# A change to a kernel

A Trainium2 kernel in Tile for eight cores. Each change is traced through the code before it is run; then its result is given, and at the end why.

## The inputs

From the reference program:

~~~python
D_MODEL = 1024
BATCH = 1
SEQ = 256
DEPTH = 2
D_FF = 2816
D_MIX = D_MODEL
POOL_CH = D_MIX // 2
POOL_WINDOWS = (2, 4, 8, 16)
POOL_GROUPS = len(POOL_WINDOWS)
POOL_GC = POOL_CH // POOL_GROUPS
CONV_CH = D_MIX - POOL_CH
CONV_WIDTH = 31
AB_IN = POOL_CH + 2 * CONV_CH
SGU_CH = D_MIX
SGU_HEADS = 8
SGU_HC = SGU_CH // SGU_HEADS
CHUNK = 128
N_EVEN = (DEPTH + 1) // 2
N_ODD = DEPTH // 2
EPS = 1e-6
kernel_name = "hybrid_pool_conv_sgu_macaron"
_drawn_inputs = setup_float32
def setup_float32(seed: int = 0) -> dict:
    key = jax.random.key(0)
    ks = iter(jax.random.split(key, 32))
    def nrm(shape, scale):
        return jax.random.normal(next(ks), shape, jnp.float32) * scale
    def gain(shape):
        return 1.0 + nrm(shape, 0.05)
    return {
        "x": nrm((BATCH, SEQ, D_MODEL), 1.0),
        "ffn1_norm": gain((DEPTH, D_MODEL)),
        "ffn1_w_in": nrm((DEPTH, D_MODEL, 2 * D_FF), D_MODEL ** -0.5),
        "ffn1_w_out": nrm((DEPTH, D_FF, D_MODEL), D_FF ** -0.5),
        "mix_norm": gain((DEPTH, D_MODEL)),
        "ffn2_norm": gain((DEPTH, D_MODEL)),
        "ffn2_w_in": nrm((DEPTH, D_MODEL, 2 * D_FF), D_MODEL ** -0.5),
        "ffn2_w_out": nrm((DEPTH, D_FF, D_MODEL), D_FF ** -0.5),
        "ab_w_in": nrm((N_EVEN, D_MODEL, AB_IN), D_MODEL ** -0.5),
        "pool_w": nrm((N_EVEN, POOL_GROUPS, POOL_GC, POOL_GC), POOL_GC ** -0.5),
        "pool_b": nrm((N_EVEN, POOL_GROUPS, POOL_GC), 0.02),
        "pool_scale": 0.5 + nrm((N_EVEN, POOL_CH), 0.05),
        "conv_w": nrm((N_EVEN, CONV_WIDTH, CONV_CH), CONV_WIDTH ** -0.5),
        "conv_b": nrm((N_EVEN, CONV_CH), 0.02),
        "conv_ln_g": gain((N_EVEN, CONV_CH)),
        "conv_ln_b": nrm((N_EVEN, CONV_CH), 0.02),
        "ab_w_out": nrm((N_EVEN, D_MIX, D_MODEL), D_MIX ** -0.5),
        "sgu_w_in": nrm((N_ODD, D_MODEL, 2 * SGU_CH), D_MODEL ** -0.5),
        "sgu_ln_g": gain((N_ODD, SGU_CH)),
        "sgu_ln_b": nrm((N_ODD, SGU_CH), 0.02),
        "sgu_w": nrm((N_ODD, SGU_HEADS, CHUNK, CHUNK), CHUNK ** -0.5),
        "sgu_b": 1.0 + nrm((N_ODD, SGU_HEADS, CHUNK), 0.05),
        "sgu_w_out": nrm((N_ODD, SGU_CH, D_MODEL), SGU_CH ** -0.5),
        "final_norm": gain((D_MODEL,)),
    }
def setup_float32(seed=0):
    import zlib
    import numpy as np
    out = dict(_drawn_inputs(seed))
    spreads = {}
    factors = {'pool_b': 7.805,
     'conv_b': 3.172,
     'conv_ln_b': 6.462,
     'sgu_ln_g': 3.727,
     'sgu_ln_b': 8.0,
     'sgu_b': 3.485}
    for name, (base, spread) in spreads.items():
        noise = np.random.default_rng([zlib.crc32(name.encode()), seed]).standard_normal(out[name].shape)
        drawn = base * np.exp(spread * noise) if base else spread * noise
        out[name] = __import__('jax').numpy.asarray(drawn.astype(out[name].dtype))
    for name, factor in factors.items():
        out[name] = (out[name] * factor).astype(out[name].dtype)
    return out
def setup_inputs():
    return {k: jnp.asarray(v).astype(jnp.bfloat16) for k, v in setup_float32(0).items()}
~~~

## The kernel

This version passes the check below. Lines that stand in the diff are not repeated here, as marked.

~~~python
import ml_dtypes
import numpy as np
import concourse.bass as bass
from concourse import mybir
EIGHT = ("core_a", "core_b", "hbm")
BF = mybir.dt.bfloat16
F32 = mybir.dt.float32
AF = mybir.ActivationFunctionType
OP = mybir.AluOpType
D, FF, FS = 1024, 2816, 352
MT = [128, 128, 96]
EPS = 1e-6
WINDOWS = (2, 4, 8, 16)
def input_shard_spec():
    return {
        "ffn1_w_out": (None, EIGHT, None),
        "ffn2_w_out": (None, EIGHT, None),
        "sgu_w": (None, EIGHT, None, None),
        "sgu_w_out": (None, EIGHT, None),
        "sgu_ln_g": (None, EIGHT),
        "sgu_ln_b": (None, EIGHT),
        "sgu_b": (None, EIGHT, None),
        "conv_w": (None, None, EIGHT),
        "conv_b": (None, EIGHT),
        "conv_ln_g": (None, EIGHT),
        "conv_ln_b": (None, EIGHT),
        "pool_w": (None, ("core_a", "core_b"), "hbm", None),
        "pool_b": (None, ("core_a", "core_b"), None),
        "pool_scale": (None, ("core_a", "core_b")),
    }
def band_matrices():
    t = np.arange(128)
    out = np.zeros((4, 128, 3, 128), np.float32)
    for g, w in enumerate(WINDOWS):
        for tt in range(128):
            lo = max(0, tt - w + 1)
            out[g, lo : tt + 1, 0, tt] = 1.0 / min(tt + 1, w)
            out[g, lo : tt + 1, 1, tt] = 1.0 / w
            for s in range(tt - w + 1, 0):
                out[g, 128 + s, 2, tt] = 1.0 / w
        out[g, t, 0, t] -= 1.0
        out[g, t, 1, t] -= 1.0
    return out.reshape(4 * 128, 384)
def kernel(tc, ins, outs):
    nc = tc.nc
    E = mybir.EngineType
    out = outs[0]
    groups = [list(range(8))]
    npbf = ml_dtypes.bfloat16
    sel_np = np.tile(np.eye(16, dtype=np.float32), (8, 1))
# ... lines 51 to 67 stand in the diff
                for n in range(2):
# ... lines 69 to 88 stand in the diff
        wab = P.tile([128, 8, 320], BF, name="wab")
        wabo_p = P.tile([128, D], BF, name="wabo_p")
        wabo_c = P.tile([64, D], BF, name="wabo_c")
        poolw = P.tile([64, 128], BF, name="poolw")
        wsg = P.tile([128, 8, 2, 128], BF, name="wsg")
        wsgo = P.tile([128, D], BF, name="wsgo")
        sgw = P.tile([128, 128], BF, name="sgw")
# ... lines 96 to 109 stand in the diff
            src = ffn_src(l)[0][k * 128:(k + 1) * 128, :].rearrange("p (g f) -> p g f", g=2)
            return dma(win[l][:, k, :, :], src[:, :, bass.ds(pid * FS, FS)])
        def load_wout(l, j):
            m = MT[j]
            return dma(wout[l][:m, j, :], ffn_src(l)[1][j * 128:j * 128 + m, :])
# ... lines 115 to 151 stand in the diff
                src = ins["sgu_w_in"][0].rearrange("(k p) (g f) -> p k g f", p=128, g=2)
                for k in range(8):
                    th.append(lambda k=k: dma(wsg[:, k, :, :], src[:, k, :, bass.ds(pid * 128, 128)]))
                th.append(lambda: dma(wsgo[:], ins["sgu_w_out"][0]))
                th.append(lambda: dma(sgw[:], ins["sgu_w"][0, 0]))
                th.append(lambda: dma(sgb_row[:], ins["sgu_b"][0]))
                th.append(lambda: dma(sgbb[:], ins["sgu_ln_b"][0, :].partition_broadcast(128)))
            else:
                for k in range(8):
                    th.append(lambda k=k: load_win(l, k))
                for j in range(3):
# ... lines 163 to 186 stand in the diff
        with tc.manual_schedule(engines={E.PE, E.DVE, E.Activation, E.Pool, E.SP}), \
                tc.collective(replica_groups=groups, shared_outs=shared, sems=n_cc) as cc:
            sem_i = [0]
            def next_sem():
                sem_i[0] += 1
                return cc.sems[sem_i[0] - 1]
            def a2a(dst, src):
                s = next_sem()
                inc = cc.remote_dma_broadcast_einops(
                    dst[:], src[:], remote_sem=s, rearrange="R (S p) f -> S (R p) f")
                cc.wait_inc(s, inc, acquire=[dst[:]])
            def allgather(dst, src, pat):
# ... lines 199 to 374 stand in the diff
                pt = psum("st", [128, 128], BF)
                nc.tensor.transpose(pt[:], msk[:], ident)
                nc.vector.tensor_copy(wT[:], pt[:])
                p2_ = psum("sel", [128, 128])
                nc.tensor.matmul(p2_[:], sgbb[:], wT[:], start=True, stop=False)
                nc.tensor.matmul(p2_[:], ones_row[:], sgb_row[:], start=False, stop=True)
                nc.vector.tensor_copy(tsg[:], p2_[:])
# ... lines 382 to 433 stand in the diff
                    return ab_slots(h)
# ... lines 435 to 471 stand in the diff
            final(1)
~~~

## The check

Each version is built for the chip and then run in the instruction-level simulator with its race detector on. The run must end, and the outputs must be finite and agree with the reference within bounds. A version can fail by a data race, a semaphore race, a deadlock, NaN or inf, wrong values, a read of memory that it has not written, or a refusal by the build. The simulator fills memory that was never written with NaN and refuses most reads of bytes that still belong to an earlier tile. Tile gives a tile its slot at its first write; tiles of one tag take their slots in the order in which the code first writes them, while other ready work may be reordered; a deadlock over slots is found when the kernel is built.

## Change 1, to the kernel above

~~~diff
--- before.py
+++ after.py
@@ -51,17 +51,14 @@
     st2_np = np.tile(np.eye(64, dtype=np.float32), (2, 1)) * 0.5
     eye_np = np.eye(128, dtype=np.float32)
     const_d = nc.inline_tensor(
-        np.concatenate([eye_np, sel_np, st2_np], axis=1).astype(npbf), name="k_consts")
+        np.concatenate([eye_np, sel_np, 0.5 * sel_np, st2_np], axis=1).astype(npbf), name="k_consts")
     band_d = nc.inline_tensor(band_matrices().astype(npbf), name="k_bands")
-    pid = nc.sync.partition_id()
+    eyef_d = nc.inline_tensor(eye_np, name="k_eyef")
     with tc.sbuf_pool(name="sb", bufs=1) as P, tc.sbuf_pool(name="wk", bufs=2) as W, \
             tc.psum_pool(name="ps", bufs=1) as PP:
-        def psum(tag, shape, dt=F32, bufs=1):
-            return PP.tile(shape, dt, tag=tag, name="ps_" + tag, bufs=bufs)
-        n_cc = 48
-        recv_a2a = {}
-        recv_ag = {}
-        recv_st = {}
+        def psum(tag, shape, dt=F32):
+            return PP.tile(shape, dt, tag=tag, name="ps_" + tag, bufs=2 if tag in "gu" else 1)
+        recv_a2a, recv_ag, recv_st, recv_rt, recv_rr = {}, {}, {}, {}, {}
         shared = []
         for h in range(2):
             for l in range(6):
@@ -69,20 +66,26 @@
                     recv_a2a[h, l, n] = P.tile([128, 512], BF, name=f"ra{h}{l}{n}")
                     shared.append(recv_a2a[h, l, n][:])
                 recv_ag[h, l] = P.tile([128, 128, 8], BF, name=f"rg{h}{l}")
-                shared.append(recv_ag[h, l][:])
+                recv_rt[h, l] = P.tile([128, 1], F32, name=f"rt{h}{l}")
+                shared += [recv_ag[h, l][:], recv_rt[h, l][:]]
+                if l < 5:
+                    recv_rr[h, l] = P.tile([128, 8, 16], F32, name=f"rr{h}{l}")
+                    shared.append(recv_rr[h, l][:])
             for m in range(2):
                 recv_st[h, m] = P.tile([128, 8, 6], F32, name=f"rs{h}{m}")
                 shared.append(recv_st[h, m][:])
+        n_cc = 68
         xt = [P.tile([128, D], BF, name=f"xt{h}") for h in range(2)]
         xown = P.tile([32, D], BF, name="xown")
-        consts = P.tile([128, 208], BF, name="consts")
+        consts = P.tile([128, 224], BF, name="consts")
         ident = consts[:, 0:128]
-        sel = consts[:, 128:144]
-        st2 = consts[:, 144:208]
-        prm = P.tile([80, 128], BF, name="prm")
+        sel = {1.0: consts[:, 128:144], 0.5: consts[:, 144:160]}
+        st2 = consts[:, 160:224]
+        eyef = P.tile([128, 128], F32, name="eyef")
+        prm0 = P.tile([56, 128], BF, name="prm0")
+        prm1 = P.tile([32, 128], BF, name="prm1")
         band = P.tile([128, 3, 128], BF, name="band")
-        win = {}
-        wout = {}
+        win, wout = {}, {}
         for l in (0, 2, 3, 5):
             win[l] = P.tile([128, 8, 2, FS], BF, name=f"win{l}")
             wout[l] = P.tile([128, 3, D], BF, name=f"wout{l}")
@@ -96,14 +99,24 @@
         sgb_row = P.tile([1, 128], BF, name="sgb_row")
         sgbb = P.tile([128, 128], BF, name="sgbb")
         convb_row = P.tile([1, 64], BF, name="convb_row")
-        ones = P.tile([128, 128], BF, name="ones")
+        ones_col = P.tile([128, 1], BF, name="ones_col")
         ones_row = P.tile([1, 128], BF, name="ones_row")
-        mhalf = P.tile([128, 16], F32, name="mhalf")
+        ones_f = P.tile([128, 128], F32, name="ones_f")
+        warm = P.tile([128, 512], BF, name="warm")
+        mhalf = P.tile([128, 1], F32, name="mhalf")
+        gvec = P.tile([128, 56], F32, name="gvec")
+        gv1 = P.tile([128, 32], F32, name="gv1")
+        pbh = P.tile([128, 1], F32, name="pbh")
+        gbuf = P.tile([128, 288], BF, name="gbuf")
+        cdiag = P.tile([128, 16, 64], BF, name="cdiag")
+        wT = P.tile([128, 128], BF, name="wT")
+        tsg = P.tile([128, 128], F32, name="tsg")
+        junk = P.tile([128, 1], F32, name="junk")
         SP = nc.sync
+        ACT = nc.scalar
         def ffn_src(l):
             i, nm = {0: (0, "ffn1"), 2: (0, "ffn2"), 3: (1, "ffn1"), 5: (1, "ffn2")}[l]
             return ins[nm + "_w_in"][i], ins[nm + "_w_out"][i]
-        pending = []
         def dma(o, i):
             return SP.dma_start(out=o, in_=i)
         def load_win(l, k):
@@ -115,37 +128,6 @@
         def load_wab(lo, hi, sec):
             src = ins["ab_w_in"][0].rearrange("(k p) f -> p k f", p=128)
             return dma(wab[:, :, lo:hi], src[:, :, bass.ds(pid * 64 + sec, 64)])
-        dma(xt[0][:], ins["x"][0, 0:128, :])
-        dma(consts[:], const_d[:, :])
-        dma(xt[1][:], ins["x"][0, 128:256, :])
-        nc.vector.memset(prm[:], 0.0)
-        for r, nm in ((0, "ffn1_norm"), (16, "mix_norm"), (32, "ffn2_norm")):
-            dma(prm[r:r + 16, :], ins[nm][:, :].rearrange("l (k p) -> (l k) p", p=128))
-        dma(prm[48:56, :], ins["final_norm"][:].rearrange("(k p) -> k p", p=128))
-        for k in range(8):
-            load_win(0, k)
-        for h in range(2):
-            dma(xown[h * 16:(h + 1) * 16, :], ins["x"][0, bass.ds(pid * 16 + h * 128, 16), :])
-        for j in range(3):
-            load_wout(0, j)
-        dma(prm[56:57, :], ins["pool_b"][0])
-        dma(prm[57:58, :], ins["pool_scale"][:, :])
-        dma(prm[58:59, 0:64], ins["conv_ln_g"][:, :])
-        dma(prm[59:60, 0:64], ins["conv_ln_b"][:, :])
-        dma(prm[60:61, :], ins["sgu_ln_g"][:, :])
-        dma(prm[61:62, :], ins["sgu_ln_b"][:, :])
-        dma(prm[64:79, :], ins["conv_w"][0, 0:30, :].rearrange("(j s) c -> j (s c)", s=2))
-        dma(prm[79:80, 0:64], ins["conv_w"][0, 30:31, :])
-        load_wab(0, 64, 512)
-        load_wab(64, 128, 512)
-        load_wab(128, 192, 1024)
-        load_wab(192, 256, 1024)
-        load_wab(256, 320, 0)
-        dma(band[:], band_d[bass.ds((pid // 2) * 128, 128), :].rearrange("p (m t) -> p m t", m=3))
-        dma(poolw[:], ins["pool_w"][0, 0])
-        dma(wabo_p[:], ins["ab_w_out"][0, bass.ds((pid // 2) * 128, 128), :])
-        dma(wabo_c[:], ins["ab_w_out"][0, bass.ds(pid * 64 + 512, 64), :])
-        dma(convb_row[:], ins["conv_b"][:, :])
         def loads_for(l):
             th = []
             if l == 4:
@@ -163,24 +145,14 @@
                     th.append(lambda j=j: load_wout(l, j))
             return th
         queue = loads_for(2) + loads_for(3) + loads_for(4) + loads_for(5)
-        def pump(ins_after, n):
+        def pump(after, n=1):
             for _ in range(n):
                 if queue:
                     d = queue.pop(0)()
                     tc.add_manual_dep(
-                        d.ins, ins_after.ins.name,
+                        d.ins, after.ins.name,
                         mybir.DependencyInfo(mybir.DependencyClass.Sync, mybir.DependencyReason.DATA),
                         reason="pace")
-        nc.vector.memset(ones[:], 1.0 / 1024.0)
-        nc.vector.memset(ones_row[:], 1.0)
-        nc.vector.memset(mhalf[:], -0.5)
-        gvec = P.tile([128, 80], F32, name="gvec")
-        gbuf = P.tile([128, 288], BF, name="gbuf")
-        nc.vector.memset(gbuf[:], 0.0)
-        cdiag = P.tile([128, 16, 64], BF, name="cdiag")
-        wT = P.tile([128, 128], BF, name="wT")
-        tsg = P.tile([128, 128], F32, name="tsg")
-        xres = {}
         def G(l):
             o = {0: 0, 1: 16, 2: 32, 3: 8, 4: 24, 5: 40, 6: 48}[l]
             return gvec[:, o:o + 8]
@@ -199,176 +171,304 @@
                 s = next_sem()
                 inc = cc.remote_dma_broadcast_einops(dst[:], src[:], remote_sem=s, repeat=pat)
                 cc.wait_inc(s, inc, acquire=[dst[:]])
-            def rsqrt(src, n, tagn):
-                r = W.tile([128, n], F32, name="rs" + tagn, tag="rs" + tagn)
-                nc.gpsimd.tensor_tensor(r[:], src, mhalf[:, 0:n], OP.pow)
+            def rsqrt(src, m, tagn):
+                r = W.tile([m, 1], F32, name="rs" + tagn, tag="rs" + tagn, bufs=4)
+                nc.gpsimd.tensor_tensor(r[:], src, mhalf[:m, :], OP.pow)
                 return r
-            xn = {}
-            def prm_setup():
-                pt = psum("sel", [128, 80], BF)
-                nc.tensor.transpose(pt[:], prm[:, :], ident[0:80, 0:80])
+            xn, xres, rrow, rtok = {}, {}, {}, {}
+            dma(xt[0][:], ins["x"][0, 0:128, :])
+            pid = SP.partition_id()
+            nc.vector.memset(warm[:], 0.0)
+            nc.vector.memset(mhalf[:], -0.5)
+            nc.vector.memset(ones_col[:], 1.0 / 1024.0)
+            nc.vector.memset(ones_row[:], 1.0)
+            nc.vector.memset(ones_f[:], 1.0)
+            nc.vector.memset(prm1[:], 0.0)
+            nc.vector.memset(gbuf[:], 0.0)
+            nc.vector.memset(junk[:], 0.0)
+            ACT.dma_start(out=consts[:], in_=const_d[:, :])
+            for r, nm in ((0, "ffn1_norm"), (16, "mix_norm"), (32, "ffn2_norm")):
+                ACT.dma_start(out=prm0[r:r + 16, :], in_=ins[nm][:, :].rearrange("l (k p) -> (l k) p", p=128))
+            ACT.dma_start(out=prm0[48:56, :], in_=ins["final_norm"][:].rearrange("(k p) -> k p", p=128))
+            ACT.activation(junk[:], mhalf[:], AF.Silu)
+            for k in range(4):
+                load_win(0, k)
+            dma(xt[1][:], ins["x"][0, 128:256, :])
+            for k in range(4, 8):
+                load_win(0, k)
+            dma(eyef[:], eyef_d[:, :])
+            for h in range(2):
+                dma(xown[h * 16:(h + 1) * 16, :], ins["x"][0, bass.ds(pid * 16 + h * 128, 16), :])
+            for j in range(3):
+                load_wout(0, j)
+            load_wab(0, 64, 512)
+            load_wab(64, 128, 512)
+            load_wab(128, 192, 1024)
+            load_wab(192, 256, 1024)
+            load_wab(256, 320, 0)
+            dma(prm1[0:1, :], ins["pool_b"][0])
+            dma(prm1[1:2, :], ins["pool_scale"][:, :])
+            dma(prm1[2:3, 0:64], ins["conv_ln_g"][:, :])
+            dma(prm1[3:4, 0:64], ins["conv_ln_b"][:, :])
+            dma(prm1[4:5, :], ins["sgu_ln_g"][:, :])
+            dma(prm1[16:31, :], ins["conv_w"][0, 0:30, :].rearrange("(j s) c -> j (s c)", s=2))
+            dma(prm1[31:32, 0:64], ins["conv_w"][0, 30:31, :])
+            dma(convb_row[:], ins["conv_b"][:, :])
+            dma(band[:], band_d[bass.ds((pid // 2) * 128, 128), :].rearrange("p (m t) -> p m t", m=3))
+            dma(poolw[:], ins["pool_w"][0, 0])
+            dma(wabo_p[:], ins["ab_w_out"][0, bass.ds((pid // 2) * 128, 128), :])
+            dma(wabo_c[:], ins["ab_w_out"][0, bass.ds(pid * 64 + 512, 64), :])
+            pw = psum("o0", [128, 512])
+            for _ in range(5):
+                nc.tensor.matmul(pw[:], warm[:, 0:128], warm[:], start=True, stop=True)
+            def prm_setup0():
+                pt = psum("g", [128, 56], BF)
+                nc.tensor.transpose(pt[:], prm0[:, :], ident[0:56, 0:56])
                 nc.vector.tensor_copy(gvec[:], pt[:])
+            def prm_setup1():
+                pt = psum("sel", [128, 32], BF)
+                nc.tensor.transpose(pt[:], prm1[:, :], ident[0:32, 0:32])
+                nc.vector.tensor_copy(gv1[:], pt[:])
+                nc.vector.tensor_scalar(pbh[:], gv1[:, 0:1], 0.5, None, OP.mult)
+                nc.vector.tensor_tensor(
+                    cdiag[:], st2.unsqueeze(1).to_broadcast([128, 16, 64]),
+                    gv1[:, 16:32].unsqueeze(2).to_broadcast([128, 16, 64]), OP.mult)
             def start(h):
+                xn[h, 0] = P.tile([128, 128, 8], BF, name=f"xn0{h}")
+                ss = W.tile([128, 1], F32, name="ss")
                 sq = W.tile([128, D], BF, name="sqs")
-                ss = W.tile([128, 1], F32, name="ss")
-                nc.scalar.activation(sq[:], xt[h][:], AF.Square, accum_out=ss[:])
+                ACT.activation(sq[:], xt[h][:], AF.Square, accum_out=ss[:])
+                pts = []
+                for n, tag in ((0, "sel"), (1, "st")):
+                    pt = psum(tag, [128, 4, 128], BF)
+                    pts.append(pt)
+                    for b in range(4):
+                        nc.tensor.transpose(pt[:, b, :], xt[h][:, (4 * n + b) * 128:(4 * n + b + 1) * 128], ident)
+                nc.vector.tensor_tensor(
+                    xn[h, 0][:, :, 0:4].rearrange("p t k -> p k t"), pts[0][:],
+                    G(0)[:, 0:4].unsqueeze(2).to_broadcast([128, 4, 128]), OP.mult)
+                for b in range(2):
+                    ACT.activation(xn[h, 0][:, :, 4 + b], pts[1][:, b, :], AF.Copy, scale=G(0)[:, 4 + b:5 + b])
+                nc.vector.tensor_tensor(
+                    xn[h, 0][:, :, 6:8].rearrange("p t k -> p k t"), pts[1][:, 2:4, :],
+                    G(0)[:, 6:8].unsqueeze(2).to_broadcast([128, 2, 128]), OP.mult)
                 ms = W.tile([128, 1], F32, name="ms1")
                 nc.vector.tensor_scalar(ms[:], ss[:], 1.0 / D, EPS, OP.mult, OP.add)
-                r = rsqrt(ms[:], 1, "1")
-                xs = W.tile([128, D], BF, name="xs")
-                nc.vector.tensor_scalar(xs[:], xt[h][:], r[:], None, OP.mult)
-                xn[h, 0] = P.tile([128, 128, 8], BF, name=f"xn0{h}")
-                for n in range(2):
-                    pt = psum(f"o{n}", [128, 4, 128], BF)
-                    for b in range(4):
-                        nc.tensor.transpose(pt[:, b, :], xs[:, (4 * n + b) * 128:(4 * n + b + 1) * 128], ident)
-                    if n == 0:
-                        nc.vector.tensor_tensor(
-                            xn[h, 0][:, :, 0:4].rearrange("p t k -> p k t"), pt[:],
-                            G(0)[:, 0:4].unsqueeze(2).to_broadcast([128, 4, 128]), OP.mult)
-                    else:
-                        for b in range(4):
-                            nc.scalar.activation(xn[h, 0][:, :, 4 + b], pt[:, b, :], AF.Copy,
-                                                 scale=G(0)[:, 4 + b:5 + b])
+                rtok[h, 0] = rsqrt(ms[:], 128, "1")
+            def start_row(h):
+                dg = W.tile([128, 128], F32, name="dg0")
+                nc.vector.tensor_scalar(dg[:], eyef[:], rtok[h, 0][:], None, OP.mult)
+                pr = psum("sel", [128, 128])
+                nc.tensor.matmul(pr[:], ones_f[:], dg[:], start=True, stop=True)
+                rrow[h, 0] = P.tile([128, 128], F32, name=f"rl{h}")
+                nc.vector.tensor_copy(rrow[h, 0][:], pr[:])
             def start_own():
-                pt = psum("sel", [128, 8, 32], BF)
+                pt = psum("st", [128, 8, 32], BF)
                 for b in range(8):
                     nc.tensor.transpose(pt[:, b, :], xown[:, b * 128:(b + 1) * 128], ident[0:32, 0:32])
                 for h in range(2):
                     xres[h] = P.tile([128, 8, 16], F32, name=f"xr{h}i")
                     nc.vector.tensor_copy(xres[h][:], pt[:, :, h * 16:(h + 1) * 16])
-            def out_mm(h, l, parts, scale):
-                last = None
-                for n in range(2):
+            def out_slots(h, l, parts, scaled):
+                def one(n):
+                    ps_ = parts()
                     po = psum(f"o{n}", [128, 512])
-                    for j, (lhs, rhs) in enumerate(parts):
-                        last = nc.tensor.matmul(po[:], lhs, rhs[:, n * 512:(n + 1) * 512],
-                                                start=j == 0, stop=j == len(parts) - 1)
+                    for j, (lhs, rhs) in enumerate(ps_):
+                        mm = nc.tensor.matmul(po[:], lhs, rhs[:, n * 512:(n + 1) * 512],
+                                              start=j == 0, stop=j == len(ps_) - 1)
                     sb = W.tile([128, 512], BF, name=f"part{h}{n}")
+                    sc = rtok[h, l][:] if scaled else 1.0
                     if n == 0:
-                        nc.scalar.activation(sb[:], po[:], AF.Copy, scale=scale)
+                        ACT.activation(sb[:], po[:], AF.Copy, scale=sc)
                     else:
-                        nc.vector.tensor_scalar(sb[:, 0:256], po[:, 0:256], scale, None, OP.mult)
-                        nc.scalar.activation(sb[:, 256:512], po[:, 256:512], AF.Copy, scale=scale)
+                        nc.vector.tensor_scalar(sb[:, 0:256], po[:, 0:256], sc, None, OP.mult)
+                        ACT.activation(sb[:, 256:512], po[:, 256:512], AF.Copy, scale=sc)
                     a2a(recv_a2a[h, l, n], sb)
-                pump(last, 5)
-            def p1(h, l):
-                pss = psum("sel", [128, 8, 16])
-                for b in range(8):
-                    nc.tensor.matmul(pss[:, b, :], recv_a2a[h, l, b // 4][:, (b % 4) * 128:(b % 4 + 1) * 128],
-                                     sel, start=True, stop=True)
-                xnew = P.tile([128, 8, 16], F32, name=f"xr{h}{l}")
-                nc.vector.tensor_tensor(xnew[:], xres[h][:], pss[:], OP.add)
-                xres[h] = xnew
-                sq = W.tile([128, 8, 16], BF, name="sq")
-                nc.scalar.activation(sq[:], xnew[:], AF.Square)
-                xg = W.tile([128, 8, 16], F32, name="xg")
-                nc.vector.tensor_tensor(xg[:], xnew[:], G(l + 1).unsqueeze(2).to_broadcast([128, 8, 16]), OP.mult)
-                return sq, xg
-            def p2(h, l, sq, xg):
-                pst = psum("st", [128, 16])
-                for b in range(8):
-                    nc.tensor.matmul(pst[:], ones[:], sq[:, b, :], start=b == 0, stop=b == 7)
-                ms = W.tile([128, 16], F32, name="ms")
-                nc.vector.tensor_scalar(ms[:], pst[:], EPS, None, OP.add)
-                r = rsqrt(ms[:], 16, "16")
-                xs = P.tile([128, 16, 8], BF, name=f"xsend{h}{l}")
-                nc.vector.tensor_tensor(xs[:].rearrange("p t k -> p k t"), xg[:],
-                                        r[:].unsqueeze(1).to_broadcast([128, 8, 16]), OP.mult)
-                dst = recv_ag[h, l]
-                allgather(dst, xs, "R p t k -> S p (R t) k")
-                xn[h, l + 1] = dst
-            def ffn_chunk(h, l, j, ht):
+                    pump(mm)
+                return [lambda: one(0), lambda: one(1)]
+            def back(h, l):
+                st = {}
+                sl = sel[1.0 if l in (1, 4) else 0.5]
+                def p1():
+                    pss = psum("sel", [128, 8, 16])
+                    for b in range(8):
+                        nc.tensor.matmul(pss[:, b, :], recv_a2a[h, l, b // 4][:, (b % 4) * 128:(b % 4 + 1) * 128],
+                                         sl, start=True, stop=True)
+                    xnew = P.tile([128, 8, 16], F32, name=f"xr{h}{l}")
+                    nc.vector.tensor_tensor(xnew[:], xres[h][:], pss[:], OP.add)
+                    xres[h] = xnew
+                    xs = P.tile([128, 16, 8], BF, name=f"xsend{h}{l}")
+                    nc.vector.tensor_tensor(xs[:].rearrange("p t k -> p k t"), xnew[:],
+                                            G(l + 1).unsqueeze(2).to_broadcast([128, 8, 16]), OP.mult)
+                    allgather(recv_ag[h, l], xs, "R p t k -> S p (R t) k")
+                    xn[h, l + 1] = recv_ag[h, l]
+                    sq = W.tile([128, 8, 16], BF, name="sq")
+                    ACT.activation(sq[:], xnew[:], AF.Square)
+                    st["sq"] = sq
+                def p2():
+                    pst = psum("st", [16, 1])
+                    for b in range(8):
+                        nc.tensor.matmul(pst[:], st["sq"][:, b, :], ones_col[:], start=b == 0, stop=b == 7)
+                    ms = W.tile([16, 1], F32, name="ms")
+                    nc.vector.tensor_scalar(ms[:], pst[:], EPS, None, OP.add)
+                    r = rsqrt(ms[:], 16, "16")
+                    allgather(recv_rt[h, l], r, "R p o -> S (R p) o")
+                    rtok[h, l + 1] = recv_rt[h, l]
+                    if l < 5:
+                        dg = W.tile([16, 16], F32, name="dg")
+                        nc.vector.tensor_scalar(dg[:], eyef[0:16, 0:16], r[:], None, OP.mult)
+                        st["dg"] = dg
+                def p3():
+                    if l == 5:
+                        return
+                    pr = psum("st", [128, 16])
+                    nc.tensor.matmul(pr[:], ones_f[0:16, :], st["dg"][:], start=True, stop=True)
+                    rs = P.tile([128, 16], F32, name=f"rsend{h}{l}")
+                    nc.vector.tensor_copy(rs[:], pr[:])
+                    allgather(recv_rr[h, l], rs, "R p t -> S p R t")
+                    rrow[h, l + 1] = recv_rr[h, l]
+                return [p1, p2, p3]
+            def row(h, l):
+                t = rrow[h, l]
+                return t[:] if l == 0 else t[:].rearrange("p r t -> p (r t)")
+            def glu_post1(h, l, j, pg):
                 m = MT[j]
-                x = xn[h, l]
-                pg = psum("g", [128, 128], bufs=2)
-                pu = psum("u", [128, 128], bufs=2)
-                for gi, pt in ((0, pg), (1, pu)):
-                    for k in range(8):
-                        nc.tensor.matmul(pt[:m, :], win[l][:, k, gi, j * 128:j * 128 + m], x[:, :, k],
-                                         start=k == 0, stop=k == 7)
-                s = W.tile([128, 128], BF, name="silu")
-                nc.scalar.activation(s[:m, :], pg[:m, :], AF.Silu)
+                t1 = W.tile([128, 128], F32, name="t1")
+                nc.vector.tensor_tensor(t1[:m, :], pg[:m, :], row(h, l)[:m], OP.mult)
+                s = W.tile([128, 128], BF, name="silu", bufs=3)
+                ACT.activation(s[:m, :], t1[:m, :], AF.Silu)
+                return s
+            def glu_post2(ht, j, s, pu):
+                m = MT[j]
                 nc.vector.tensor_tensor(ht[:m, j, :], s[:m, :], pu[:m, :], OP.mult)
             def ffn_slots(h, l):
                 ht = W.tile([128, 3, 128], BF, name=f"ht{h}")
-                return [lambda j=j: ffn_chunk(h, l, j, ht) for j in range(3)] + [
-                    lambda: out_mm(h, l, [(ht[:MT[j], j, :], wout[l][:MT[j], j, :]) for j in range(3)], 0.5)]
-            def back(h, l):
                 st = {}
-                def a():
-                    st["v"] = p1(h, l)
-                def b():
-                    p2(h, l, *st["v"])
-                return [a, b]
+                def mm8(j, gi, pt):
+                    m = MT[j]
+                    x = xn[h, l]
+                    for k in range(8):
+                        mm = nc.tensor.matmul(pt[:m, :], win[l][:, k, gi, j * 128:j * 128 + m], x[:, :, k],
+                                              start=k == 0, stop=k == 7)
+                    return mm
+                def gate(j):
+                    pg = psum("g", [128, 128])
+                    mm = mm8(j, 0, pg)
+                    st[j] = glu_post1(h, l, j, pg)
+                    pump(mm)
+                def up(j):
+                    pu = psum("u", [128, 128])
+                    mm = mm8(j, 1, pu)
+                    glu_post2(ht, j, st[j], pu)
+                    pump(mm)
+                def parts():
+                    return [(ht[:MT[j], j, :], wout[l][:MT[j], j, :]) for j in range(3)]
+                fr = []
+                for j in range(3):
+                    fr += [lambda j=j: gate(j), lambda j=j: up(j)]
+                return fr + out_slots(h, l, parts, True)
+            def ffn0_first():
+                h, l = 0, 0
+                ht = W.tile([128, 3, 128], BF, name=f"ht{h}")
+                tags = [("g", "u"), ("g", "u"), ("o0", "o1")]
+                pt = [[psum(t, [128, 128]) for t in tt] for tt in tags]
+                for k in range(8):
+                    for j in range(3):
+                        m = MT[j]
+                        for gi in range(2):
+                            nc.tensor.matmul(pt[j][gi][:m, :], win[l][:, k, gi, j * 128:j * 128 + m],
+                                             xn[h, l][:, :, k], start=k == 0, stop=k == 7)
+                start_row(0)
+                start(1)
+                for j in (2, 0, 1):
+                    s = glu_post1(h, l, j, pt[j][0])
+                    glu_post2(ht, j, s, pt[j][1])
+                def parts():
+                    return [(ht[:MT[j], j, :], wout[l][:MT[j], j, :]) for j in (2, 0, 1)]
+                for f in out_slots(h, l, parts, True):
+                    f()
             utok = {}
-            def ab_setup():
-                nc.vector.tensor_tensor(
-                    cdiag[:], st2.unsqueeze(1).to_broadcast([128, 16, 64]),
-                    gvec[:, 64:80].unsqueeze(2).to_broadcast([128, 16, 64]), OP.mult)
             def ab_slots(h):
                 l = 1
                 st = {}
                 cols = slice(30 + h * 128, 158 + h * 128)
                 colu = slice(29 + h * 128, 157 + h * 128)
-                def m1():
+                def m_g():
                     x = xn[h, l]
-                    pg = psum("u", [128, 128], bufs=2)
+                    pg = psum("u", [128, 128])
                     for k in range(8):
-                        nc.tensor.matmul(pg[:], wab[:, k, 128:256], x[:, :, k], start=k == 0, stop=k == 7)
-                    pa = psum("g", [128, 128], bufs=2)
+                        mm = nc.tensor.matmul(pg[:], wab[:, k, 128:256], x[:, :, k], start=k == 0, stop=k == 7)
+                    t1 = W.tile([128, 128], F32, name="t1")
+                    nc.vector.tensor_tensor(t1[:], pg[:], row(h, l), OP.mult)
+                    th = W.tile([128, 128], F32, name="th")
+                    ACT.activation(th[:], t1[:], AF.Tanh, scale=0.5)
+                    st["th"] = th
+                    pump(mm)
+                def m_a():
+                    x = xn[h, l]
+                    pa = psum("g", [128, 128])
                     for k in range(8):
-                        nc.tensor.matmul(pa[:], wab[:, k, 0:128], x[:, :, k], start=k == 0, stop=k == 7)
-                    th = W.tile([128, 128], F32, name="th")
-                    nc.scalar.activation(th[:], pg[:], AF.Tanh, scale=0.5)
-                    nc.vector.scalar_tensor_tensor(gbuf[0:64, cols], th[0:64, :], 1.0, pa[0:64, :], OP.add, OP.mult)
-                    nc.vector.scalar_tensor_tensor(gbuf[64:128, colu], th[64:128, :], 1.0, pa[64:128, :], OP.add, OP.mult)
-                    pu = psum("u", [128, 64], bufs=2)
+                        mm = nc.tensor.matmul(pa[:], wab[:, k, 0:128], x[:, :, k], start=k == 0, stop=k == 7)
+                    ar = W.tile([128, 128], F32, name="ar")
+                    nc.vector.tensor_tensor(ar[:], pa[:], row(h, l), OP.mult)
+                    th = st["th"]
+                    nc.vector.scalar_tensor_tensor(gbuf[0:64, cols], th[0:64, :], 1.0, ar[0:64, :], OP.add, OP.mult)
+                    nc.vector.scalar_tensor_tensor(gbuf[64:128, colu], th[64:128, :], 1.0, ar[64:128, :], OP.add, OP.mult)
+                    pump(mm)
+                def m_u():
+                    x = xn[h, l]
+                    pu = psum("u", [128, 64])
                     for k in range(8):
-                        nc.tensor.matmul(pu[:], x[:, :, k], wab[:, k, 256:320], start=k == 0, stop=k == 7)
+                        mm = nc.tensor.matmul(pu[:], x[:, :, k], wab[:, k, 256:320], start=k == 0, stop=k == 7)
                     utok[h] = P.tile([128, 64], BF, name=f"utok{h}")
-                    nc.scalar.copy(utok[h][:], pu[:])
-                def m2():
-                    py = psum("g", [128, 64], bufs=2)
+                    ACT.activation(utok[h][:], pu[:], AF.Copy, scale=rtok[h, l][:])
+                    pump(mm)
+                def m_c():
+                    py = psum("g", [128, 64])
                     nc.tensor.matmul(py[:], ones_row[:], convb_row[:], start=True, stop=False)
                     for j in range(16):
                         o = h * 128 + 2 * j
-                        nc.tensor.matmul(py[:], gbuf[:, o:o + 128], cdiag[:, j, :], start=False, stop=j == 15)
-                    ysb = W.tile([128, 64], F32, name="ysb")
+                        mm = nc.tensor.matmul(py[:], gbuf[:, o:o + 128], cdiag[:, j, :], start=False, stop=j == 15)
                     bst = P.tile([128, 6], F32, name=f"bst{h}0")
                     nc.vector.bn_stats(bst[:], py[:])
                     allgather(recv_st[h, 0], bst, "R p s -> S p R s")
-                    nc.scalar.copy(ysb[:], py[:])
+                    ysb = W.tile([128, 64], F32, name="ysb")
+                    ACT.copy(ysb[:], py[:])
                     st["y"] = ysb
-                    pp = psum("u", [64, 128], bufs=2)
+                    pump(mm)
+                def m_p():
+                    pp = psum("u", [64, 128])
                     if h == 0:
                         nc.tensor.matmul(pp[:], utok[0][:], band[:, 0, :], start=True, stop=True)
                     else:
                         nc.tensor.matmul(pp[:], utok[1][:], band[:, 1, :], start=True, stop=False)
                         nc.tensor.matmul(pp[:], utok[0][:], band[:, 2, :], start=False, stop=True)
                     pl = W.tile([64, 128], BF, name="pl")
-                    nc.scalar.copy(pl[:], pp[:])
-                    pm = psum("u", [128, 128], bufs=2)
-                    nc.tensor.matmul(pm[:], poolw[:], pl[:], start=True, stop=True)
+                    ACT.copy(pl[:], pp[:])
+                    st["pl"] = pl
+                def m_m():
+                    pm = psum("u", [128, 128])
+                    mm = nc.tensor.matmul(pm[:], poolw[:], st["pl"][:], start=True, stop=True)
                     mp = W.tile([128, 128], BF, name="mp")
-                    nc.vector.tensor_scalar(mp[:], pm[:], pbh[:], gvec[:, 57:58], OP.add, OP.mult)
+                    nc.vector.tensor_scalar(mp[:], pm[:], pbh[:], gv1[:, 1:2], OP.add, OP.mult)
                     st["mp"] = mp
-                def m3():
+                    pump(mm)
+                def m_l():
                     mv = W.tile([128, 2], F32, name="mv")
                     nc.vector.bn_aggr(mv[:], recv_st[h, 0][:].rearrange("p r s -> p (r s)"))
                     ve = W.tile([128, 1], F32, name="ve")
                     nc.vector.tensor_scalar(ve[:], mv[:, 1:2], EPS, None, OP.add)
-                    r = rsqrt(ve[:], 1, "v")
+                    r = rsqrt(ve[:], 128, "v")
                     yn = W.tile([128, 64], BF, name="yn")
                     nc.vector.tensor_scalar(yn[:], st["y"][:], mv[:, 0:1], r[:], OP.subtract, OP.mult)
-                    pt = psum("st", [64, 128], BF)
+                    pt = psum("g", [64, 128], BF)
                     nc.tensor.transpose(pt[:], yn[:], ident)
                     mc = W.tile([64, 128], BF, name="mc")
-                    nc.scalar.activation(mc[:], pt[:], AF.Silu, bias=gvec[0:64, 59:60], scale=gvec[0:64, 58:59])
+                    ACT.activation(mc[:], pt[:], AF.Silu, bias=gv1[0:64, 3:4], scale=gv1[0:64, 2:3])
                     st["mc"] = mc
-                def m4():
-                    out_mm(h, l, [(st["mp"][:], wabo_p[:]), (st["mc"][:], wabo_c[:])], 1.0)
-                return [m1, m2, m3, m4]
+                def parts():
+                    return [(st["mp"][:], wabo_p[:]), (st["mc"][:], wabo_c[:])]
+                return [m_g, m_a, m_u, m_c, m_p, m_m, m_l] + out_slots(h, l, parts, False)
             def sgu_setup():
                 msk = W.tile([128, 128], BF, name="msk")
                 nc.gpsimd.affine_select(msk[:], sgw[:], [[-1, 128]], OP.is_ge, 0.0, base=0, channel_multiplier=1)
@@ -382,52 +482,60 @@
             def sgu_slots(h):
                 l = 4
                 st = {}
-                def m1():
+                def m_v():
                     x = xn[h, l]
-                    pv = psum("g", [128, 128], bufs=2)
+                    pv = psum("g", [128, 128])
                     for k in range(8):
-                        nc.tensor.matmul(pv[:], x[:, :, k], wsg[:, k, 1, :], start=k == 0, stop=k == 7)
+                        mm = nc.tensor.matmul(pv[:], x[:, :, k], wsg[:, k, 1, :], start=k == 0, stop=k == 7)
                     v = W.tile([128, 128], F32, name="v")
-                    nc.scalar.activation(v[:], pv[:], AF.Gelu)
+                    ACT.activation(v[:], pv[:], AF.Gelu, scale=rtok[h, l][:])
                     bst = P.tile([128, 6], F32, name=f"bst{h}1")
                     nc.vector.bn_stats(bst[:], v[:])
                     allgather(recv_st[h, 1], bst, "R p s -> S p R s")
                     st["v"] = v
-                    pu = psum("u", [128, 128], bufs=2)
+                    pump(mm)
+                def m_u():
+                    x = xn[h, l]
+                    pu = psum("u", [128, 128])
                     for k in range(8):
-                        nc.tensor.matmul(pu[:], wsg[:, k, 0, :], x[:, :, k], start=k == 0, stop=k == 7)
+                        mm = nc.tensor.matmul(pu[:], wsg[:, k, 0, :], x[:, :, k], start=k == 0, stop=k == 7)
+                    t1 = W.tile([128, 128], F32, name="t1")
+                    nc.vector.tensor_tensor(t1[:], pu[:], row(h, l), OP.mult)
                     u = W.tile([128, 128], F32, name="usg")
-                    nc.scalar.activation(u[:], pu[:], AF.Gelu)
+                    ACT.activation(u[:], t1[:], AF.Gelu)
                     st["u"] = u
-                def m2():
+                    pump(mm)
+                def m_m():
                     mv = W.tile([128, 2], F32, name="mv")
                     nc.vector.bn_aggr(mv[:], recv_st[h, 1][:].rearrange("p r s -> p (r s)"))
                     ve = W.tile([128, 1], F32, name="ve")
                     nc.vector.tensor_scalar(ve[:], mv[:, 1:2], EPS, None, OP.add)
-                    r = rsqrt(ve[:], 1, "v")
+                    r = rsqrt(ve[:], 128, "v")
                     vn = W.tile([128, 128], BF, name="vn")
                     nc.vector.tensor_scalar(vn[:], st["v"][:], mv[:, 0:1], r[:], OP.subtract, OP.mult)
-                    pm = psum("g", [128, 128], bufs=2)
+                    pm = psum("g", [128, 128])
                     nc.tensor.matmul(pm[:], vn[:], wT[:], start=True, stop=True)
                     z = W.tile([128, 128], F32, name="z")
-                    nc.vector.scalar_tensor_tensor(z[:], pm[:], gvec[:, 60:61], tsg[:], OP.mult, OP.add)
+                    nc.vector.scalar_tensor_tensor(z[:], pm[:], gv1[:, 4:5], tsg[:], OP.mult, OP.add)
                     zu = W.tile([128, 128], BF, name="zu")
                     nc.vector.tensor_tensor(zu[:], z[:], st["u"][:], OP.mult)
                     st["zu"] = zu
-                def m3():
-                    out_mm(h, l, [(st["zu"][:], wsgo[:])], 1.0)
-                return [m1, m2, m3]
+                def parts():
+                    return [(st["zu"][:], wsgo[:])]
+                return [m_v, m_u, m_m] + out_slots(h, l, parts, False)
             def final(h):
                 x = xn[h, 6]
+                r = rtok[h, 6]
                 osb = P.tile([128, D], BF, name=f"osb{h}")
                 for n in range(2):
                     pt = psum(f"o{n}", [128, 4, 128], BF)
                     for b in range(4):
                         nc.tensor.transpose(pt[:, b, :], x[:, :, 4 * n + b], ident)
+                    flat = pt[:].rearrange("p a b -> p (a b)")
                     if n == 0:
-                        nc.vector.tensor_copy(osb[:, 0:512], pt[:].rearrange("p a b -> p (a b)"))
+                        nc.vector.tensor_scalar(osb[:, 0:512], flat, r[:], None, OP.mult)
                     else:
-                        nc.scalar.copy(osb[:, 512:1024], pt[:].rearrange("p a b -> p (a b)"))
+                        ACT.activation(osb[:, 512:1024], flat, AF.Copy, scale=r[:])
                 SP.dma_start(out=out[0, h * 128:(h + 1) * 128, :], in_=osb[:])
             def front(h, l):
                 if l == 1:
@@ -435,37 +543,44 @@
                 if l == 4:
                     return sgu_slots(h)
                 return ffn_slots(h, l)
-            prm_setup()
+            PLAN = {0: "fffbffbffb", 1: "ffbfbfbffffff", 4: "fbfbbfff"}
+            def merge(f, b, plan):
+                f, b = list(f), list(b)
+                for ch in plan:
+                    q = f if ch == "f" else b
+                    if q:
+                        q.pop(0)()
+                for q in (b, f):
+                    while q:
+                        q.pop(0)()
+            def plan(l):
+                return PLAN.get(l, "fffbffbfbf")
+            prm_setup0()
             start(0)
-            start(1)
+            ffn0_first()
             start_own()
-            pbh = P.tile([128, 1], F32, name="pbh")
-            nc.vector.tensor_scalar(pbh[:], gvec[:, 56:57], 0.5, None, OP.mult)
+            start_row(1)
             for l in range(6):
-                fa = front(0, l)
-                bb = back(1, l - 1) if l else []
-                fa[0]()
+                if l:
+                    merge(front(0, l), back(1, l - 1), plan(l))
                 if l == 0:
-                    ab_setup()
-                fa[1]()
-                if bb:
-                    bb[0]()
-                fa[2]()
-                if bb:
-                    bb[1]()
-                for f in fa[3:]:
-                    f()
+                    prm_setup1()
                 if l == 3:
                     sgu_setup()
-                fb = front(1, l)
-                ba = back(0, l)
-                fb[0]()
-                fb[1]()
-                ba[0]()
-                fb[2]()
-                ba[1]()
-                for f in fb[3:]:
-                    f()
+                f = front(1, l)
+                if l == 3:
+                    o = f[5]
+                    def pre(o=o):
+                        o()
+                        ACT.activation(junk[:], mhalf[:], AF.Gelu)
+                    f[5] = pre
+                if l == 4:
+                    o = f[1]
+                    def post(o=o):
+                        o()
+                        ACT.activation(junk[:], mhalf[:], AF.Silu)
+                    f[1] = post
+                merge(f, back(0, l), plan(l))
             final(0)
             for f in back(1, 5):
                 f()
~~~

### Trace

1. Hunks in order.
 - Constants: a halved `sel` joins `const_d` (224 columns), `eyef_d` is new, and `psum` computes its own `bufs`.
 - Receive buffers: `recv_rt` [128,1] and `recv_rr` [128,8,16] are added, with `n_cc = 68`.
 - Parameters: `prm` splits into `prm0` (56 rows) and `prm1` (32 rows). `ones` is replaced by `ones_col` and `ones_f`. `warm`, `junk`, `gv1` and others are added.
 - The setup loads and memsets move inside the schedule, some onto `ACT`. `pid` moves with them, and `pump` defaults to one load.
 - The norm scale leaves `xn` and travels as `rtok` (token on the partition) and `rrow` (token on the free axis).
 - `back` has three stages, fronts have finer slots, and `ffn0_first` opens six PSUM groups.
 - The tail uses `merge` and `PLAN`, with dummy activations into `junk`.

2. Constants. 128 + 16 + 16 + 64 = 224. The slices 128:144, 144:160 and 160:224 match the concatenation, and `sl = sel[1.0 if l in (1, 4) else 0.5]` carries the 0.5 that `out_mm` used to apply. `tag in "gu"` holds for "g" and "u" only, since "sel", "st", "o0" and "o1" are not substrings. Banks: 2+2+1+1+1+1 = 8, exactly the PSUM.

3. Is 68 enough semaphores? The a2a transfers are 2·6·2 = 24, the `xn` gathers 12, the `recv_rt` gathers 12, `recv_rr` 2·5 = 10 and the statistics 4, so 62. Each transfer has its own semaphore and its own receive buffer, used once. No increment can meet another's wait, and no buffer is overwritten while being read.

4. Are the parameters written in full? `prm0` has no memset, but rows 0–15, 16–31, 32–47 and 48–55 are loaded, all 56. `G` uses offsets up to 48+8 = 56. `prm1` is zeroed by `nc.vector.memset(prm1[:], 0.0)` before its partial loads. Its rows are 0 pool_b, 1 pool_scale, 2 and 3 the conv norm, 4 sgu_ln_g, 16–30 the tap pairs, and 31 the last tap. The readers match: `pbh` from column 0, `gv1[:, 1:2]`, `scale=gv1[0:64, 2:3]` with bias 3:4, `gv1[:, 4:5]`, and `gv1[:, 16:32]` for `cdiag`. The dropped `sgu_ln_b` row had no reader; `sgbb` is loaded by the queue.

5. Is `pid` read before it exists? `queue = loads_for(2) + ...` runs earlier, but its lambdas use `pid` only when popped, and `src` in the l == 4 branch needs no `pid`. The first use is `load_win(0, k)`, after the assignment.

6. Pacing: is each weight load traced before its matmul? The queue has 11+11+12+11 = 45 loads. Pumps: `ffn0_first` 2, front(1,0) 8, then each l = 1 front 5+2 = 7. That gives 24 before front(0,2), so all of `win[2]`, `wout[2]` and all 11 loads of layer 3 are issued. Layer 2 adds 16, giving 40. Front(0,3) adds 8, which empties the queue before `sgu_setup` reads `sgw` and `sgbb`. Each load waits on a matmul already traced, so no backward wait arises.

7. `start(h)`. The unscaled `xt[h]` is transposed into "sel" and "st". Blocks 0–3 are written by DVE, 4 and 5 by ACT, 6 and 7 by DVE, so every `xn` element is written. DVE's `ms` needs only ACT's earlier Square. `rtok[h, 0]` is the rsqrt tile, two of four slots.

8. `ffn0_first`. At k = 0 the first writes go g, u, g, u, o0, o1. The "g" tile of `prm_setup0` was released by the copy into `gvec`, and the warm-up's "o0" after its matmuls. Could six open groups clear one another? The Trainium skill's PSUM page says `first_mm` clears the bank containing the output; here each group has its own bank, so accumulation survives.
 Could slots deadlock? `start_row(0)` takes "sel", DVE copies it out, and then `start(1)` takes "sel" and "st". None needs the six open tiles. The j = 2 pair is consumed first, freeing o0 and o1 for `out_slots`, whose `ht` operands depend only on g and u. The cycle suspected there does not exist.

9. Values. `rrow[0,0]` is `ones_f`.T @ diag(r): every partition holds r over tokens. `t1 = pg * row`, Silu, times an unscaled `pu`, and the output rows are scaled by `rtok`. That equals r·silu(r·g)·u followed by the output weight, which is right because r is constant per token. Conv: tanh takes r, `ar` takes r, and 0.5 is in `st2`. `utok` has tokens on partitions and takes `rtok`. SGU: v is scaled inside Gelu, u by the row. `out_slots(..., False)` is used for both mixers, which already include r. `final` scales by `rtok[h, 6]`.

10. `back`. `pst` [16,1] = `sq[:, b, :]`.T @ `ones_col`, eight accumulations at 1/1024: the mean square per token. The gather "R p o -> S (R p) o" puts core R's token p on partition 16R+p, the same order as "(R t)" in `recv_ag`. p3 contracts 16 partitions of `ones_f` with diag(r) [16,16] to give [128,16]; `recv_rr` flattens as (r t), the same order. At l = 5 p3 returns, and `rrow[h,6]` has no reader.

11. Merge order. At l = 0, plan "fffbffbffb" puts p1, p2 and p3 of half 0 inside front(1,0), so `rrow[0,1]` and `rtok[0,1]` exist before front(0,1). `start_own` and `start_row(1)` come before the loop. A middle trip, l = 4: m_v, p1, m_u, p2, p3, m_m, two outputs; the values front(0,4) uses were set during front(1,3). At the end, back(0,5) drains before `final(0)`, and back(1,5) before `final(1)`. Within a front, m_c to m_m to m_l keep their `st` keys in order.

12. Operand legality. `t1` has one PSUM input. `th[64:128]` and `ar[64:128]` start in one quadrant. Pool's pow reads SBUF `ms`, `ve` and `mhalf` only. The fp32 matmuls write fp32 PSUM. `junk` is written, never read.

13. Space. Receive buffers about 55 KB, FFN weights 69.6 KB, the other P tiles about 51 KB, W about 29 KB: about 205,000 bytes against about 208 KiB usable by the SBUF page. The margin is about 8 KB, not tight within 5 KiB.

14. Weighing. No step found a fault. The riskiest new access is the read of `recv_rt` and `recv_rr` by the next front; `cc.wait_inc(s, inc, acquire=[dst[:]])` in `allgather` closes it. How that helper treats a [16,1] source is not printed, which leaves some doubt. The forecast is that the version will pass.

Verdict before the run: it passes the check (chance of passing: 77 in 100).

### Result

The version passed the check.

## Why change 1 passed

A near version deadlocked:

~~~text
concourse.bass_interp.DeadlockException: Deadlock detected!
Tile ps_sel_354 (needed by I-355, InstMatmult from kernel.py::246) is waiting for a slot of tag 'sel' of pool 'ps' (bufs=1); all of that tag's slots are held by ps_sel_346.
Tile rr00_348 (needed by I-349, InstTensorCopy from kernel.py::264) is waiting for a slot of tag 'rr00' (without tag= or offset=, a tile's tag is its name) of pool 'sb' (bufs=1); all of that tag's slots are held by rr00_107.
If the tiles on a line above must be live at the same time, raise bufs= for their tag or give some of them another tag.
[cut]
~~~

From that version to this one:

~~~diff
--- before.py
+++ after.py
@@ -261,5 +261,5 @@
                 pr = psum("sel", [128, 128])
                 nc.tensor.matmul(pr[:], ones_f[:], dg[:], start=True, stop=True)
-                rrow[h, 0] = P.tile([128, 128], F32, name=f"rr0{h}")
+                rrow[h, 0] = P.tile([128, 128], F32, name=f"rl{h}")
                 nc.vector.tensor_copy(rrow[h, 0][:], pr[:])
             def start_own():
~~~

The easiest place to break was the destination of the copy in `start_row`. The line is `rrow[h, 0] = P.tile([128, 128], F32, name=f"rl{h}")`. Pool `sb` has `bufs=1`, and by the message a tile without `tag=` takes its name as its tag, so every live tile in `P` without a `tag=` or a `bufs=` of its own needs its own name.

The near version named this tile `f"rr0{h}"`. For h = 0 that is `rr00`, which `recv_rr[0, 0]` already has through `name=f"rr{h}{l}"`. The message shows `rr00_348`, needed by I-349, an InstTensorCopy, waiting on `rr00_107`; the printed code gives that name to no other tile in `P`, so it is that receive buffer. Its readers are in the half 0 front of layer 1, traced far later.

The copy therefore could not empty `ps_sel_346`, likely `pr`. `ps_sel_354`, needed by I-355, likely the first transpose of `start(1)`, could not get the only "sel" slot. With `rl0` and `rl1`, which no other tile in `P` uses, the copy runs and "sel" is freed. For h = 1 the old name would have met `recv_rr[0, 1]`, also `rr01` (not run).

The near version was stopped at build, so it has no program for a chip.

The trace in hindsight. The outcome was foreseen, but the naming risk was not closed. Step 8 came nearest: "DVE copies it out, and then `start(1)` takes "sel" and "st"" is the near version's chain. It holds only if the copy's destination gets a slot, and the tag of `rl{h}` was not compared with the other names in `P`.

One clause of step 8 is false: the `ht` operands of `out_slots` do not depend only on g and u, since the j = 2 slice of `ht` is made from the o0 and o1 tiles. The conclusion stands, because that pair is read out before `out_slots` first writes o0 again. The other steps hold. Recounted: 24+12+12+10+4 = 62 transfers; 11+11+12+11 = 45 loads; 2+8+7+7 = 24 pumps before front(0,2), then 40; eight PSUM banks.

The run settles the doubt in step 14 about the [16,1] source, and that the space in step 13 suffices.

To carry over. When a change adds formatted tile names to a `bufs=1` pool, expand every name over its indices and compare it with all live names there, since a tile without `tag=` shares slots by name.
